# A change to a kernel

A Trainium2 kernel in raw Bass. Each change is traced through the code before it is run; then its result is given, and at the end why.

## The inputs

From the reference program:

~~~python
D_MODEL = 2048
BATCH = 1
SEQ = 512
DEPTH = 2
HEAD_DIM = 128
ROPE_DIM = HEAD_DIM // 4
ROPE_THETA = 500000.0
Q_BLOCK = 128
NSA_HEADS = 6
NSA_KV_HEADS = 2
NSA_GROUP = NSA_HEADS // NSA_KV_HEADS
CMP_LEN = 32
CMP_STRIDE = 16
SLC_LEN = 64
SLC_TOPK = 16
WINDOW = 512
FORCE_BONUS = 1.0e4
GDN_HEADS = 6
GDN_CONV = 4
GDN_CHUNK = 64
SB_HEADS = 4
NSA_W = NSA_HEADS * HEAD_DIM
KV_W = NSA_KV_HEADS * HEAD_DIM
GDN_W = GDN_HEADS * HEAD_DIM
SB_W = SB_HEADS * HEAD_DIM
MIX_W = NSA_W + GDN_W + SB_W
IN_SPLITS = (NSA_W, KV_W, KV_W, KV_W, KV_W, KV_W, KV_W, 3 * NSA_HEADS, NSA_W,
             3 * GDN_W, GDN_HEADS, GDN_HEADS, GDN_W,
             SB_W, SB_W, SB_W, SB_W)
IN_COLS = sum(IN_SPLITS)
DEEPNORM_ALPHA = (2 * DEPTH) ** 0.25
DEEPNORM_BETA = (8 * DEPTH) ** -0.25
LN_EPS = 1e-5
RMS_EPS = 1e-6
NEG_INF = -1e30
kernel_name = 'hybrid_nsa_gdn_stickbreak_trunk'
~~~

The reference program's inputs, by name, type and shape:

~~~text
x: float32 [1, 512, 2048]
c: float32 [1, 2048]
positions: int32 [1, 512]
w_mod: float32 [2, 2048, 6144]
b_mod: float32 [2, 6144]
w_in: float32 [2, 2048, 8222]
w_out: float32 [2, 2048, 2048]
ln_g: float32 [2, 2048]
ln_b: float32 [2, 2048]
cmp_pe_k: float32 [2, 32, 128]
cmp_pe_v: float32 [2, 32, 128]
cmp_w1_k: float32 [2, 4096, 128]
cmp_w2_k: float32 [2, 128, 128]
cmp_w1_v: float32 [2, 4096, 128]
cmp_w2_v: float32 [2, 128, 128]
gdn_conv_w: float32 [2, 4, 2304]
gdn_a_log: float32 [2, 6]
gdn_dt_bias: float32 [2, 6]
gdn_norm_g: float32 [2, 128]
~~~

## The kernel

This version passes the check below. Parts that the changes do not touch are left out, as marked.

~~~python
from contextlib import ExitStack
import numpy as np
import concourse.bass as bass
from concourse import mybir
F32 = mybir.dt.float32
F32R = mybir.dt.float32r
I32 = mybir.dt.int32
ALU = mybir.AluOpType
ACT = mybir.ActivationFunctionType
AX = mybir.AxisListType.X
P = 128
DEPTH, SEQ, DM, HD = 2, 512, 2048, 128
# ... lines 13 to 29 left out
KT = DM // P
TT = SEQ // P
NS = 4
HALF = 8 * P
N_SMALL = 30
MIX_T = (NSA_W + GDN_W + SB_W) // P
SMALL_HALVES = 4
# ... lines 37 to 62 left out
        counts = [3] * 4 + [0] * 6 + [1] * 8 + [0] * 2 + [2, 1, 2, 1] * 2
    elif l < DEPTH - 1:
        counts = [1, 1, 2, 2] + [1] * 6 + [2, 2] + [1] * 6 + [0] * 2 + [2, 1, 1, 1] * 2
    else:
        counts = [int(j < 4 or 10 <= j < 16 or 20 <= j < 26) for j in range(2 * GROUP_TILES)]
    mods, m = [], 0
    for n in counts:
        mods.append(list(range(m, m + n)))
        m += n
    return mods
ORDER_C = mixed(range(GROUP_TILES), 0)
ORDER_MODS = [[order_group(l, g) for g in range(KVH)] for l in range(DEPTH)]
ORDER_D = {4: (0,), 5: (1,), 6: (2,), 7: (3,), 8: (4, 5), 9: (6, 7)}
ORDER_SIDE = [[[[("D", d) for d in ORDER_D.get(j, ())] + [("M", m) for m in mods[j]] for j in range(2 * GROUP_TILES)]
# ... lines 77 to 83 stand in the diff
    for j in range(2 * tiles):
        n = mods * (j + 1) // (2 * tiles) - m - (tiles == 2 and mods > 0 and j < 3)
        items += [("C", *divmod(j, 2))] + [("M", m + i) for i in range(n)]
        m += n
    return items
ORDER_SB = [[order_sb(len(tiles), 8 if l < DEPTH - 1 else 0) for tiles in SB_TILES] for l in range(DEPTH)]
def stream_index():
    keys = []
    for l in range(DEPTH):
        for g in range(KVH):
            for kind, *at in group_items(l < DEPTH - 1):
                keys.append(("mod", l + 1, g, *at) if kind == "M" else (kind, l, g, *at))
        lot, k = 0, 0
        for items in [FIRST_TILE] + [GDN_ITEMS] * GDN_H + [SB_ITEMS] * (SB_H - 2) + [SB_2_ITEMS, SB_3_ITEMS]:
            for kind, *at in items:
                keys.append(("mod", l, 2, at[0] + 2 * k) if kind == "M" else ("lot", l, lot + at[0], at[1]))
            lot += sum(item[0] == "C" for item in items) // 2
            k += sum(item[0] == "M" for item in items) // 2
        keys += [("out", l, n, k2) for n in range(TT) for k2 in range(KT // 2)]
    return {key: i for i, key in enumerate(keys)}
STREAM = stream_index()
def order_lots(l):
    keys, lot, k = [], 0, 0
    for items in [FIRST_TILE] + [GDN_ITEMS] * GDN_H + ORDER_SB[l]:
        for kind, *at in items:
            keys.append(("mod", l, 2, at[0] + 2 * k) if kind == "M" else ("lot", l, lot + at[0], at[1]))
        lot += sum(item[0] == "C" for item in items) // 2
        k += sum(item[0] == "M" for item in items) // 2
    return keys
LAYER_TILES = KVH * GROUP_TILES + (N_LOTS - 1) * LOT
# ... lines 114 to 124 stand in the diff
    return next(p for p, (_, end) in enumerate(PIECES) if k < end)
LAST_ORDER = (0, 1, 2, 3, 6, 7, 4, 5)
LATE = KT // 4
def out_order(n):
    return LAST_ORDER if n == TT - 1 else range(KT // 2)
def layout(l):
    group = len(ORDER_C)
    at, n = {"group": SMALL_HALVES, "group_len": group}, SMALL_HALVES + KVH * group
    at["first"] = n
    n += len(FIRST_TILE)
    at["gdn"] = n
    n += GDN_H * len(GDN_ITEMS)
    for h in range(SB_H):
        at[f"sb_{h}"] = n
# ... lines 139 to 186 left out
def build(nc, x, positions, c, b_mod, mod0, small_cols, stream, small, lns, const, out, where, layers=DEPTH):
    x_norm = nc.dram_tensor("x_norm", (TT, P, DM), F32, kind="Internal").ap()
    ctx = ExitStack()
    with ctx:
# ... lines 191 to 195 left out
        ring = sb("ring", [P, NS, HALF])
# ... lines 197 to 209 left out
        cact = sb("cact", [P, 2, KT])
# ... lines 211 to 228 left out
            at, n = SMALL_AT[name]
            return sm_all[:, at:at + n]
        w2 = small_part("w2").rearrange("p (a n) -> p a n", a=2)
        peT = small_part("pe").rearrange("p (a t) -> p a t", a=2)
        taps, gnorm = small_part("taps"), small_part("norm_g")
        ident, ones = C("ident"), C("ones")
        ln_before = small_part("ln_before").rearrange("p (a k) -> p a k", a=2)
        xres = arena[:, 0:16, :].rearrange("p (t a) b -> p t (a b)", t=TT)
        gateb = yT[:, 0:4, :].rearrange("p a b -> p (a b)")
        ln_gb = yT[:, 4:12, :].rearrange("p (a b) c -> p a (b c)", a=2)
        side = yT[:, 8:16, :].rearrange("p (a b) c -> p a (b c)", a=NS)
        acc0 = [acc[:, :], arena[:, 16:20, :].rearrange("p a b -> p (a b)")]
        mod_ring = yT[:, :, :].rearrange("p (a b) c -> p a (b c)", a=NS)
# ... lines 242 to 248 stand in the diff
        def tiles(ap):
            return ap.rearrange("p (t n) -> p t n", t=TT)
        def over(ap, shape):
            return ap.broadcast_to(shape)
        BIG, NARROW, LOWER = (P, TT, P), (P, TT, HALF_C), (HALF_C, TT, HALF_C)
        NW = TT * HALF_C
        TOP, LOW = slice(0, HALF_C), slice(HALF_C, P)
        def narrow(ap):
            return ap[:, 0:NW].rearrange("p (t n) -> p t n", t=TT)
        def own(ap, half):
            at = (TOP, LOW)[half]
            return tiles(ap)[at, :, at]
        def cross(ap):
# ... lines 262 to 267 left out
        early_dst = [v_raw[0], v_raw[1], kS, szq[1], kW, qT[1]]
# ... lines 269 to 275 left out
        def S(name):
            if name not in semaphores:
                semaphores[name] = ctx.enter_context(nc.semaphore(name))
            return semaphores[name]
# ... lines 280 to 290 left out
        CREDITS = {"mod_used": NS, "split_used": 2, "p_copied": 1, "rot_used": 1, "exp_done": 1,
# ... lines 292 to 295 left out
        for i in range(NS):
# ... lines 297 to 300 left out
        def after(name, n):
            return n + CREDITS.get(name, 0)
# ... lines 303 to 332 left out
        def split_of_group(l, g):
            return l * SPLITS + SMALL_HALVES + g * (2 * GROUP_TILES)
        def split_of_lot(l, n):
            return l * SPLITS + SMALL_HALVES + 2 * KVH * GROUP_TILES + (n - 1) * (2 * LOT)
        def turn_of_group(l, g):
            return (HALVES_AT[l] + LAYOUTS[l]["group"]) // NS + g * (LAYOUTS[l]["group_len"] // NS)
        def place(l, kind, p, more=0):
            at = HALVES_AT[l] + LAYOUTS[l][kind] + p
            return at % NS, at // NS + more
        def side_place(l, g, item):
            at = SIDE_AT[l] + SIDE[l][g].index(item)
            return at % NS, at // NS + g * (len(SIDE[l][g]) // NS)
        FIRST_SUMS = len(PIECES) - 2
        def mods_at(piece):
            return PIECES[piece][0] + piece + 1
        def z_at(k):
            return k + piece_of(k) + 2
        def mod_load(i):
            piece, n = (0, i) if i < 16 else (1 + (i - 16) // 8, (i - 16) % 8)
            rows = 2 if piece == 0 else 4
            part, j = divmod(n, KT // rows)
            return piece, 1 - part, rows, j * rows, slice(PIECES[piece][0] * P, PIECES[piece][1] * P)
        turn_of_out = [(HALVES_AT[l] + LAYOUTS[l]["out"]) // NS for l in range(DEPTH)]
        sums_before = [2 + l + 2 * min(l, DEPTH - 1) for l in range(DEPTH)]
        @block.sync
        def _(sp):
            sp.dma_start(cst[:, :], const).then_inc(S("const_in"), 16)
            sp.dma_start(cact[:, 1, :], c[0].rearrange("(p k) -> p k", k=KT)).then_inc(S("const_in"), 16)
            sp.dma_start(raw[0:32, 0, TAPS - 1:].bitcast(I32), positions.broadcast_to((32, SEQ)))\
                .then_inc(S("const_in"), 16)
            def load_mod(i):
                piece, part, rows, k, cols = mod_load(i)
                src = mod0[part * KT + k:part * KT + k + rows, :, cols].rearrange("a p n -> p a n")
                sp.wait_ge(S("mod_used"), i + 1)
                sp.dma_start(mod_ring[:, i % NS, :].rearrange("p (a n) -> p a n", a=rows), src)\
                    .then_inc(S(f"side_in{i % NS}"), 16)
            def load_x(piece):
                cols = slice(PIECES[piece][0] * P, PIECES[piece][1] * P)
                sp.dma_start(xres[:, :, cols], x[0].rearrange("(t p) n -> p t n", p=P)[:, :, cols]).then_inc(S("x_in"), 16)
            def load_early(j):
                slot = j % NS
                sp.wait_ge(S(f"raw_free{slot}"), j // NS + 1)
                if j in SMALL_LOADS:
                    sp.dma_start(ring[:, slot, 0:4 * N_SMALL], small_cols[0, SMALL_LOADS.index(j)])\
                        .then_inc(S(f"slot_in{slot}"), 16)
# ... lines 378 to 388 stand in the diff
                    load_x((4, 18, 25).index(i))
                if i == 14:
                    sp.dma_start(sm_all[:, :], small[0]).then_inc(S("small_in"), 16)
                for j in behind_mod.get(i, ()):
                    load_early(j)
            for j in range(10, EARLY_LOADS):
                load_early(j)
            for l in range(layers):
                for i in range(SMALL_HALVES if l else 0):
                    sp.wait_ge(S(f"raw_free{i}"), HALVES_AT[l] // NS + 1)
                    sp.dma_start(ring[:, i, 0:4 * N_SMALL], small_cols[l, i]).then_inc(S(f"slot_in{i}"), 16)
                def load(p, key):
                    slot, turn = (HALVES_AT[l] + p) % NS, (HALVES_AT[l] + p) // NS
                    sp.wait_ge(S(f"raw_free{slot}"), turn + 1)
# ... lines 403 to 412 left out
                for g in range(KVH):
                    early, issued = l == 0 and g == 0, 0
                    for j, item in enumerate(ORDER_C):
                        if early and j < 2 * EARLY:
                            continue
                        if early and j == 2 * EARLY:
                            sp.wait_ge(S("mod_used"), after("mod_used", 2 * KT))
                            for what in SIDE[l][g][0:NS]:
                                load_side(g, what)
                            issued = NS
# ... lines 423 to 426 left out
                        if early:
                            ahead = SIDE_AHEAD.get(j, ahead)
# ... lines 429 to 448 left out
        def _(pe):
# ... lines 450 to 472 left out
            def column_tile(tile, split, b, k0, k1):
                for k in range(k0, k1):
                    half, i = divmod(k, KT // 2)
                    if k == 0:
                        pe.wait_ge(S("p_copied"), tile)
                    if i == 0 or k == k0:
                        pe.wait_ge(S("split_ready"), split + half + 1)
                    hi, lo = (w[:, half, i * P:(i + 1) * P] for w in (w_hi, w_lo))
                    mm(PJ[b][:, :], hi, h_hi[:, k, :], start=(k == 0), stop=False)
                    mm(PJ[b][:, :], hi, h_lo[:, k, :], start=False, stop=False)
                    last = mm(PJ[b][:, :], lo, h_hi[:, k, :], start=False, stop=(k == KT - 1))
                    if i == KT // 2 - 1:
                        last.then_inc(S("split_used"), 1)
            def lot_products(l, h, fill, s):
                for i, k0, k1 in parts(fill, s):
                    column_tile(tile_of_lot(l, 1) + h * LOT + (i + 1), split_of_lot(l, 1) + h * (2 * LOT) + 2 * (i + 1),
                                (i + 1) % 2, k0, k1)
            def reduce_mod(sums, n):
                pe.wait_ge(S("mod_sum"), n + FIRST_SUMS)
                for k in range(KT):
                    last = mm(MB[:, k:k + 1], sums[:, k * P:(k + 1) * P], ones[:, 0:1], start=True, stop=True)
# ... lines 494 to 506 left out
            def reduce_piece(piece):
                first, end = PIECES[piece]
                pe.wait_ge(S("mod_sum"), piece + 1)
                if piece:
                    pe.wait_ge(S("z_ready"), z_at(first - 1))
                for part in range(2):
                    for k in range(first, end):
                        at = part * (end - first) + k - first
                        last = mm(XB[:, at:at + 1], acc0[part][:, k * P:(k + 1) * P], ones[:, 0:1], start=True, stop=True)
                last.then_inc(S("mod_done"), 1)
            def turn_x(k):
                piece = piece_of(k)
                if k > PIECES[piece][0]:
                    pe.wait_ge(S("z_ready"), z_at(k - 1))
                else:
                    pe.wait_ge(S("z_ready"), mods_at(piece))
                    pe.wait_ge(S("x_in"), (piece + 1) * 16)
                for t in range(TT):
                    last = tr(XB[:, t * P:(t + 1) * P], xres[:, t, k * P:(k + 1) * P], ident)
                last.then_inc(S("xT_done"), 1)
            def early_small(k):
                j, i = SMALL_LOADS[k // 4], k % 4
# ... lines 529 to 538 left out
            def early_tile(piece, tile, i0=0, i1=None):
                first, end = PIECES[piece]
                j, n = early_load(piece, tile), end - first
                i1 = n if i1 is None else i1
                opens, closes = (True, True) if piece == 0 else (tile % 2 == 0, tile % 2 == 1)
                if opens and i0 == 0:
                    pe.wait_ge(S("split_ready"), j + 1)
                for i in range(i0, i1):
                    k, at = first + i, (0 if piece == 0 else tile % 2 * SEQ) + i * P
                    hi, lo = (w[:, j % 2, at:at + P] for w in (w_hi, w_lo))
                    mm(EB[tile][:, :], hi, h_hi[:, k, :], start=(k == 0), stop=False)
                    mm(EB[tile][:, :], hi, h_lo[:, k, :], start=False, stop=False)
                    last = mm(EB[tile][:, :], lo, h_hi[:, k, :], start=False, stop=(k == KT - 1))
                if closes and i1 == n:
                    last.then_inc(S("split_used"), 1)
            reduce_piece(0)
            for k in range(8):
                turn_x(k)
                if k >= 3:
                    early_small(k - 3)
            for k in range(5, 8):
                early_small(k)
            for tile in range(3):
                early_tile(0, tile)
            reduce_piece(1)
# ... lines 564 to 586 stand in the diff
            early_tile(2, 1)
            small_turned(0)
            for tile in range(2, EARLY):
                early_tile(2, tile)
            for l in range(layers):
                if l:
                    pe.wait_ge(S("norm_act"), 3 * l)
                    pe.wait_ge(S("norm_dve"), l)
                for k in range(KT + LAG if l else 0):
                    if k < KT:
                        if k >= 4:
                            pe.wait_ge(S(("h_even", "h_odd")[k % 2]), l * (KT // 2) + k // 2 - 1)
                        for t in range(TT):
                            last = tr(XT[k % 4][:, t * P:(t + 1) * P], xres[:, t, k * P:(k + 1) * P], ident)
                        last.then_inc(S("xT_done"), 1)
                    if k >= LAG:
                        j = k - LAG
                        pe.wait_ge(S("h_ready"), l * KT + j + 1)
                        piece, i = divmod(j, KT // SMALL_HALVES)
                        if i == 0:
                            pe.wait_ge(S("split_ready"), l * SPLITS + piece + 1)
                        hi, lo = (w[:, piece % 2, i * N_SMALL:(i + 1) * N_SMALL] for w in (w_hi, w_lo))
# ... lines 609 to 614 left out
                def group(g):
                    G, early = l * KVH + g, l == 0 and g == 0
                    def load_tile(tile, k0=0, k1=KT):
                        column_tile(l * LAYER_TILES + g * GROUP_TILES + tile,
                                    split_of_group(l, g) + 2 * tile, tile % 2, k0, k1)
                    def copied(tile):
                        pe.wait_ge(S("p_copied"), after("p_copied", l * LAYER_TILES + g * GROUP_TILES + tile + 1))
                    def compress(d):
                        which, part = divmod(d, NS)
# ... lines 624 to 626 left out
                        pe.wait_ge(S(f"side_in{slot}"), (turn + (2 * KT // NS + 1)) * 16)
                        for i in range(CMP_LEN // NS):
                            t, strip = part * (CMP_LEN // NS) + i, i % NS * 32
                            last = mm(TB[which][strip:strip + N_CMP, 0:HD],
                                      blocks_kv[which][:, t * N_CMP:(t + 1) * N_CMP],
                                      side[:, slot, i * HD:(i + 1) * HD],
                                      start=(part == 0 and i < NS), stop=(part == NS - 1 and i >= CMP_LEN // NS - NS))
                        last.then_inc(S(f"side_free{slot}"), 1)
                    def load_and_compress(tile):
                        for half in range(2):
                            load_tile(tile, half * (KT // 2), (half + 1) * (KT // 2))
                            for d in ORDER_D[2 * tile + half]:
                                compress(d)
                    def turn_v(which, src):
                        pe.wait_ge(S("cmp_parts"), G * 2 + which + 1)
                        transposes(TB[which], src).then_inc(S("vT_done"), 1)
                    def hidden():
                        pe.wait_ge(S("cmp_parts"), G * 2 + 2)
                        for which in range(2):
                            last = mm(hid_sum[:, which, :], cmp_part[:, which, :], C("sum4"), start=True, stop=True)
                        last.then_inc(S("hidT_done"), 1)
                    def second_product():
                        pe.wait_ge(S("hidT_ready"), G + 1)
                        mm(SB_[0][:, 0:N_CMP], w2[:, 0, :], cmpb[:, 2, 0:N_CMP], start=True, stop=True)
# ... lines 651 to 661 stand in the diff
                        load_tile(6, KT // 2, KT)
                        compress(2)
                        compress(3)
                        load_tile(7, 0, KT // 4)
                        turn_v(0, early_dst[3])
                        compress(4)
                        compress(5)
                        load_tile(7, KT // 4, KT // 2)
                        compress(6)
                        compress(7)
                        load_tile(7, KT // 2, 3 * KT // 4)
                        hidden()
                        turn_v(1, early_dst[5])
                        load_tile(7, 3 * KT // 4, 7 * KT // 8)
                        second_product()
                        load_tile(7, 7 * KT // 8, KT)
                    else:
                        if g == 0:
                            load_tile(0, 0, 3)
                            small_turned(l)
                            load_tile(0, 3, KT // 2)
                            gate_sums(l, SB_[0])
                            load_tile(0, KT // 2, KT)
                        else:
                            load_tile(0)
                        load_tile(1)
# ... lines 688 to 690 left out
                        copied(3)
                        turn_v(0, v_raw[0])
                        load_tile(5, 0, KT // 2)
                        hidden()
                        load_tile(5, KT // 2, KT)
                        load_tile(6, 0, KT // 2)
                        copied(5)
                        turn_v(1, v_raw[1])
                        second_product()
                        load_tile(6, KT // 2, KT)
                        load_tile(7)
                    for r in range(GROUP):
# ... lines 703 to 710 left out
                        for s in range(NSA_STEPS):
                            if l < DEPTH - 1 and r == GROUP - 1 and s == NSA_STEPS - 1:
                                reduce_mod(acc, g + (sums_before[l] + 1))
                            for i, k0, k1 in parts(nsa_fill, s):
                                load_tile(8 + 2 * r + i, k0, k1)
# ... lines 716 to 768 left out
                def delta(h, first, last):
# ... lines 770 to 772 left out
                    for s in range(GDN_STEPS):
# ... lines 774 to 807 left out
                        if s == REC - 3:
                            pe.wait_ge(S("gdn_T"), D * 2 * len(LEVELS) + 2 * len(LEVELS))
                            for t in range(TT):
                                made = mm(narrow(TB[1])[LOW, t, :], lastT[:, t, :], inv_n[TOP, t, :], start=True, stop=True)
                            made.then_inc(S("gdn_CT"), 1)
                            for t in range(TT):
                                for rows in (TOP, LOW):
                                    made = mm(narrow(SB_[0])[rows, t, :], inv_n[rows, t, :], ident[rows, rows], start=True, stop=True)
                            made.then_inc(S("gdn_TCT"), 1)
                        if s == REC - 2:
                            pe.wait_ge(S("gdn_lv"), D * N_LEVELS + N_LEVELS)
                            pe.wait_ge(S("gdn_Tt"), D * 3 + 1)
                            for t in range(TT):
                                made = mm(narrow(SB_[0])[TOP, t, :], lv_n[LOW, t, :], own(inv_T, 1)[:, t, :],
                                          start=True, stop=True)
                            made.then_inc(S("gdn_TCT"), 1)
# ... lines 824 to 829 left out
                        if REC <= s < GDN_STEPS - 1:
# ... lines 831 to 846 left out
                            else:
# ... lines 848 to 850 left out
                                made = mm(OB[:, at], vnew[:, i % 2, :], A(16)[:, at], start=False, stop=True)
                                if i == TT - 1:
                                    made.then_inc(S("gdn_o"), 1)
                        if s == GDN_STEPS - 1 and last:
                            tail(h)
                for part, k, end in (("norm_k", 0, 4), ("decay", 4, 6), (None, 6, KT)):
                    column_tile(tile_of_lot(l, 1), split_of_lot(l, 1), 0, k, end)
# ... lines 858 to 864 left out
                def stick(h):
                    B = l * SB_H + h
                    last_head = h == SB_H - 1
                    for s in range(SB_STEPS):
                        for i, k0, k1 in parts(sb_fill[h], s):
                            head, tile = SB_TILES[h][i]
                            column_tile(tile_of_lot(l, GDN_H + head) + tile, split_of_lot(l, GDN_H + head) + 2 * tile,
# ... lines 872 to 874 left out
                        if s == (2 if last_head else 0):
                            pe.wait_ge(S("p_copied"), after("p_copied", tile_of_lot(l, GDN_H + h) + 3))
# ... lines 877 to 885 left out
                        if 1 <= s <= TT:
# ... lines 887 to 889 left out
                            run, own_at, past_at = TB[0], slice(j * P, (j + 1) * P), slice((j + 1) * P, SEQ)
                            if s > 1:
                                pe.wait_ge(S("sb_arg"), B * TT + s - 1)
                                mm(run[:, past_at], C("cumul"), A(9 + j + 1)[:, 0:w - P],
                                   start=False, stop=True, skip_group_check=True)
                                mm(run[:, past_at], C("after"), A(9 + j)[:, P:w],
                                   start=False, stop=True, skip_group_check=True)
                            mm(run[:, own_at], C("after"), A(9 + j)[:, 0:P],
# ... lines 898 to 914 left out
                for n in range(TT):
                    outs = (bank[2:6], ODD)[n % 2]
# ... lines 917 to 955 left out
        def _(act):
            def fn(*args, **kw):
                made = act.activation(*args, **kw)
                act.drain()
                return made
            def copy_tile(split, dst, b, scale=1.0):
                act.wait_ge(S("split_used"), after("split_used", split))
                fn(dst, PJ[b][:, :], ACT.Copy, scale=scale).then_inc(S("p_copied"), 1)
# ... lines 964 to 975 left out
            fn(cact[:, 0, :], cact[:, 1, :], ACT.Tanh, scale=0.5).then_inc(S("act_ready"), 1)
# ... lines 977 to 981 left out
            for piece, (first, end) in enumerate(PIECES):
                n = end - first
                act.wait_ge(S("mod_done"), piece + 1)
                fn(h_mod[:, 0, first:end], XB[:, n:2 * n], ACT.Identity, bias=1.0)
                fn(h_mod[:, 1, first:end], XB[:, 0:n], ACT.Copy).then_inc(S("z_ready"), 1)
                for k in range(first, end):
# ... lines 988 to 990 left out
                    fn(zbuf(k), XB[:, :], ACT.Identity, scale=h_mod[:, 0, k:k + 1], bias=h_mod[:, 1, k:k + 1])\
# ... lines 992 to 995 left out
            def early_copy(tile):
                copied_at = early_load(len(PIECES) - 1, tile) + 1
                act.wait_ge(S("split_used"), after("split_used", copied_at))
                fn(early_dst[tile], EB[tile][:, :], ACT.Copy).then_inc(S("p_copied"), 1)
            for l in range(layers):
# ... lines 1001 to 1012 left out
                small_at = l * SPLITS + SMALL_HALVES if l else SMALL_LOADS[-1] + 1
# ... lines 1014 to 1028 left out
                if l == 0:
                    for tile in range(2, EARLY):
# ... lines 1031 to 1042 left out
                def group(g):
# ... lines 1044 to 1046 left out
                    def copy_group(tile, dst, scale=1.0):
                        copy_tile(split_of_group(l, g) + (2 * tile + 2), dst, tile % 2, scale)
                    def copy_z(tile, H):
                        act.wait_ge(S("split_used"), after("split_used", split_of_group(l, g) + (2 * tile + 2)))
# ... lines 1051 to 1053 left out
                        act.drain().then_inc(S("p_copied"), 1)
                        act.sem_inc(S("z_tanh"), 1)
                    def copy_parts(which):
                        slot, turn = side_place(l, g, ("D", which * NS + NS - 1))
                        act.wait_ge(S(f"side_free{slot}"), after(f"side_free{slot}", turn + 1))
                        fn(cmp_part[:, which, :], TB[which][:, 0:HD], ACT.Copy).then_inc(S("cmp_parts"), 1)
                    def swap_halves(j, x, n):
                        act.wait_ge(S("rot_used"), after("rot_used", G * 6 + j))
                        for half in range(2):
                            act.dma_start(rope_a[half * ROPE_HALF:(half + 1) * ROPE_HALF, 0:n],
                                          x[(1 - half) * ROPE_HALF:(2 - half) * ROPE_HALF, 0:n]).then_inc(S("rot_done"), 16)
                    def swap_copied(j, x, tile):
                        act.wait_ge(S("p_copied"), after("p_copied", l * LAYER_TILES + g * GROUP_TILES + tile + 1))
                        swap_halves(j, x, SEQ)
                    def copy_v(which, dst):
                        act.wait_ge(S("vT_done"), G * 2 + which + 1)
                        fn(dst, TB[which][:, :], ACT.Copy).then_inc(S("v_ready"), 1)
                    def hidden_tanh():
                        act.wait_ge(S("hidT_done"), G + 1)
# ... lines 1073 to 1079 stand in the diff
                        swap_copied(2, qT[0], 6)
                        copy_parts(1)
                        hidden_tanh()
                    else:
                        copy_group(0, v_raw[0])
                        copy_group(1, v_raw[1])
                        copy_group(2, kS)
                        swap_copied(0, kS, 2)
                        copy_parts(0)
                        copy_group(3, v_raw[0])
                        copy_group(4, kW)
                        copy_parts(1)
                        swap_copied(1, kW, 4)
                        copy_v(0, vS)
                        hidden_tanh()
                        copy_group(5, v_raw[1])
# ... lines 1096 to 1102 left out
                    if not early:
                        copy_group(6, qT[0], -SCALE)
                        swap_copied(3, qT[0], 6)
                    copy_z(7, G * GROUP)
                    for r in range(GROUP):
                        H = G * GROUP + r
                        for s in range(NSA_STEPS):
                            for i in ended(nsa_fill, s):
                                if r == GROUP - 1:
                                    copy_tile(split_of_group(l, g) + (26 + 2 * i), raw[
                                        :, bass.ds(g * 2 + i, 1), TAPS - 1:].rearrange("p a n -> p (a n)"), i)
                                else:
                                    if i == 0:
                                        copy_group(8 + 2 * r, qT[(r + 1) % 2], -SCALE)
# ... lines 1117 to 1278 left out
                for j in range(LATE, KT // 2):
                    p = HALVES_AT[l] + LAYOUTS[l]["out"] + (TT - 1) * (KT // 2) + j
                    act.wait_ge(S(f"slot_in{p % NS}"), (p // NS + 1) * 16)
                    act.wait_ge(S("split_used"), after("split_used", base + j - LATE + 1))
                    fn(late_half(0, j), ring[:, p % NS, :], ACT.Copy).then_inc(S("late_hi"), 1)
# ... lines 1284 to 1301 left out
        def _(pool):
# ... lines 1303 to 1315 left out
            M, Ad = ALU.mult, ALU.add
# ... lines 1317 to 1322 left out
            for i, phase in enumerate((np.pi / 2, 0.0)):
                r = rope_cs[:, i, :]
                ts(n, angle, float(1 / two_pi), float(phase / two_pi), M, Ad)
                ts(n, n, 12582912.0, None, Ad)
                ts(n, n, 12582912.0, None, ALU.subtract)
                for step, c_ in enumerate((c1, c2, c3)):
                    ts(part, n, -c_, None, M)
                    pool.tensor_tensor(r, part, angle if step == 0 else r, Ad)
                    pool.drain()
                ts(r, r, float(phase), None, Ad)
# ... lines 1333 to 1341 left out
                    pool.tensor_tensor(w_lo[:, par, at], ring[:, slot, at], w_hi[:, par, at].bitcast(F32),
                                       ALU.subtract)
                pool.drain().then_inc(S("split_ready"), 1)
                pool.sem_inc(S(f"raw_free{slot}"), 1)
            def low_of_h(k):
                pool.wait_ge(S("h_hi_ready"), k + 1)
                pool.tensor_tensor(h_lo[:, k, :], zbuf(k), h_hi[:, k, :].bitcast(F32), ALU.subtract)
                pool.drain().then_inc(S("h_ready"), 1)
            def split_items(items, l, kind, n, more=0, first=0):
                done = first
                for p, item in enumerate(items):
                    if item[0] == "C" and p >= first:
                        slot, turn = place(l, kind, p, more)
                        split(slot, turn, n + done, done % 2)
# ... lines 1356 to 1362 stand in the diff
                        split(j % NS, j // NS, j, j % 2, 4 * N_SMALL if j in SMALL_LOADS else HALF)
                else:
                    for i in range(SMALL_HALVES):
                        split(i, HALVES_AT[l] // NS, l * SPLITS + i, i % 2, 4 * N_SMALL)
                for g in range(KVH):
                    split_items(ORDER_C, l, "group", split_of_group(l, g),
                                g * (LAYOUTS[l]["group_len"] // NS), 0 if l or g else 2 * EARLY)
                n1 = split_of_lot(l, 1)
                split_items(FIRST_TILE, l, "first", n1)
                for h in range(GDN_H):
                    split_items(GDN_ITEMS, l, "gdn", h * (2 * LOT) + (n1 + 2), h * (len(GDN_ITEMS) // NS))
                for h in range(SB_H):
                    head, tile = SB_TILES[h][0]
                    split_items(ORDER_SB[l][h], l, f"sb_{h}", split_of_lot(l, GDN_H + head) + 2 * tile)
                for n in range(TT):
                    for k2 in range(KT // 2 if n < TT - 1 else LATE):
                        split(k2 % NS, n * (KT // 2 // NS) + (turn_of_out[l] + k2 // NS),
                              n * (KT // 2) + (split_of_lot(l, N_LOTS) + k2), k2 % 2)
                for j in range(LATE, KT // 2):
                    pool.wait_ge(S("late_hi"), l * (KT // 2 - LATE) + j - LATE + 1)
                    hi, lo = late_half(0, j), late_half(1, j)
                    for i in range(0, HALF, SEQ):
                        pool.tensor_tensor(lo[:, i:i + SEQ], ring[:, j % NS, i:i + SEQ],
                                           hi[:, i:i + SEQ].bitcast(F32), ALU.subtract)
                    pool.drain().then_inc(S("split_ready"), 1)
                    pool.sem_inc(S(f"raw_free{j % NS}"), 1)
        @block.vector
        def _(dve):
            def drained(op):
                def run(*args, **kw):
                    made = op(*args, **kw)
                    dve.drain()
                    return made
                return run
            tt, ts, stt, cp, reduce, reciprocal, bn_stats, bn_aggr, fill, shuffle = map(drained, (
                dve.tensor_tensor, dve.tensor_scalar, dve.scalar_tensor_tensor, dve.tensor_copy,
                dve.tensor_reduce, dve.reciprocal, dve.bn_stats, dve.bn_aggr, dve.memset, dve.stream_shuffle))
            M, Ad, Su, Mx = ALU.mult, ALU.add, ALU.subtract, ALU.max
            sync = dve.drain
            for sums in acc0:
                fill(sums, 0.0).then_inc(S("acc_zero"), 1)
            dve.wait_ge(S("const_in"), 48)
            dve.wait_ge(S("pool_ready"), 1)
            dve.wait_ge(S("act_ready"), 1)
            stt(cact[:, 1, :], cact[:, 0, :], 1.0, cact[:, 1, :], Ad, M)
            ts(cact[:, 1, :], cact[:, 1, :], 0.5, None, M)
            cp(mask_r[:, 0, :], ident)
            cp(mask_r[:, 1, :], C("causal"))
            def rope(j_count, x32, n, at):
                dve.wait_ge(S("rot_done"), (j_count + 1) * 32)
                tt(rope_b[:, 0:n], x32, rope_cs[:, 0, at], M)
                tt(rope_a[:, 0:n], rope_a[:, 0:n], rope_cs[:, 1, at], M)
                tt(x32, rope_a[:, 0:n], rope_b[:, 0:n], Ad).then_inc(S("roped"), 1)
                dve.sem_inc(S("rot_used"), 1)
            dve.wait_ge(S("bmod_in"), 32)
            for i in range(2 * KT):
                piece, part, rows, k, cols = mod_load(i)
# ... lines 1420 to 1426 stand in the diff
            def add_mods(l, g, j, first=0, end=None):
                for m in ORDER_MODS[l][g][j][first:end]:
                    if m == 0:
                        dve.wait_ge(S("bmod_in"), (sums_before[l] + 1 + (g if l < DEPTH - 1 else 0)) * 16)
                    slot, turn = side_place(l, g, ("M", m))
                    sums = acc[:, m % 2 * HALF:(m % 2 + 1) * HALF]
                    k = m // 2 + (0 if l < DEPTH - 1 else g * (KT // 2))
                    dve.wait_ge(S(f"side_in{slot}"), (turn + (2 * KT // NS + 1)) * 16)
                    stt(sums, side[:, slot, :], cact[:, 1, k:k + 1], sums, M, Ad).then_inc(S(f"side_free{slot}"), 1)
            dve.wait_ge(S("mod_done"), len(PIECES))
            fill(acc[:, :], 0.0).then_inc(S("acc_zero"), 1)
            for j in range(4):
                add_mods(0, 0, j)
            dve.wait_ge(S("act_ready"), 2)
            def add_mod(m, items, l, kind, more=0, k_first=0):
# ... lines 1442 to 1446 left out
                stt(part, ring[:, slot, :], cact[:, 1, k], part, M, Ad).then_inc(S(f"raw_free{slot}"), 1)
            for l in range(layers):
                has_next = l < DEPTH - 1
                dve.wait_ge(S("small_in"), l * 16 + 16)
                if l:
                    stt(h_mod[:, 0, :], modT[:, 1, :], 1.0, ln_before[:, 0, :], Ad, M)
                    stt(h_mod[:, 1, :], modT[:, 1, :], 1.0, ln_before[:, 1, :], Ad, M)
                    tt(h_mod[:, 1, :], h_mod[:, 1, :], modT[:, 0, :], Ad)
                for k in range(KT + 2 if l else 0):
                    if k < KT and k % 2 == 0:
                        dve.wait_ge(S("xT_done"), l * KT + k + 1)
                        ts(A(16 + k % 4), XT[k % 4][:, :], h_mod[:, 0, k:k + 1], h_mod[:, 1, k:k + 1], M, Ad)\
# ... lines 1459 to 1468 left out
                tt(ga, small[:, :, 24:30], over(small_part("dt_bias").unsqueeze(1), small_shape), Ad).then_inc(S("ga_ready"), 1)
                ts(gates[:, :, :], th[:, :, 0:18], 0.5, 0.5, M, Ad)
                ts(coef[:, 1, :, :], th[:, :, 18:24], 0.5, 0.5, M, Ad)
# ... lines 1472 to 1474 left out
                stt(sp_, ga, 0.0, ln, Mx, Ad)
                ts(coef[:, 2, :, :], coef[:, 1, :, :], 0.5, None, M)
                stt(coef[:, 0, :, :], sp_, -1.0, over(ea[:, :].unsqueeze(1), small_shape), M, M).then_inc(S("g_ready"), 1)
                dve.wait_ge(S("gc_done"), l + 1)
                gc = coef[:, 3, :, :].rearrange("p t h -> p (t h)")
                sums_of_g = SB_[0] if l else XB
# ... lines 1481 to 1491 left out
                def group(g):
# ... lines 1493 to 1498 left out
                    for which in range(2):
                        if not early:
                            add_mods(l, g, 1 + which)
                        dve.wait_ge(S("p_copied"), after("p_copied", l * LAYER_TILES + g * GROUP_TILES + which + 1))
                        src = v_raw[which]
                        windows = bass.AP(src.tensor, src.offset, [src.ap[0], [1, CMP_LEN], [CMP_STRIDE, N_CMP]])
                        tt(blocks_kv[which][:, 0:CMP_LEN * N_CMP].rearrange("p (t n) -> p t n", n=N_CMP), windows,
                           over(peT[:, which, :].unsqueeze(2), (P, CMP_LEN, N_CMP)), Ad).then_inc(S("blocks_ready"), 1)
                    first = CMP_LEN - 1
                    cmp_at = slice(first, first + (N_CMP - 1) * CMP_STRIDE + 1, CMP_STRIDE)
                    def hidden_silu():
                        dve.wait_ge(S("cmp_tanh"), G + 1)
                        stt(cmpb[:, 2:4, 0:N_CMP], hid_tanh, 1.0, hid_sum, Ad, M).then_inc(S("hidT_ready"), 1)
# ... lines 1512 to 1535 left out
                    def silu_z(H, dst):
                        dve.wait_ge(S("z_tanh"), H + 1)
                        stt(dst, z_tanh, 1.0, z_raw, Ad, M).then_inc(S("sz_ready"), 1)
                    for r in range(GROUP):
                        H = G * GROUP + r
                        for s in range(NSA_STEPS):
                            if s == 0:
# ... lines 1543 to 1546 left out
                                stt(cmp_s, scores, -1.0, C("cmp_add").rearrange("p (t n) -> p t n", t=TT), M, Ad)\
# ... lines 1548 to 1552 left out
                                reduce(sm, cmp_s, AX, Ad)
# ... lines 1554 to 1590 left out
                        stt(yT[:, bass.ds(g * GROUP + r, 1), :].rearrange("p a n -> p (a n)"), OB[:, :], 0.5,
# ... lines 1592 to 1598 left out
                def first_conv(k):
# ... lines 1600 to 1605 left out
                    else:
                        stt(A(12), raw[:, 0, k:k + SEQ], conv_h[:, k, 1:2], A(12), M, Ad)
# ... lines 1608 to 1613 left out
                stt(A(0), A(13), 1.0, A(12), Ad, M).then_inc(S("gdn_silu"), 1)
                if not has_next:
                    sync().then_inc(S("mod_sum"), 1)
                def conv(h, src, dst, part, first, end):
                    if first == 0:
                        dve.wait_ge(S("p_copied"), after("p_copied", tile_of_lot(l, h) + src + 1))
                    for k in range(first, end):
# ... lines 1621 to 1623 left out
                        else:
                            stt(A(dst), x_, tap, A(dst), M, Ad)
# ... lines 1626 to 1628 left out
                def front(h, part):
# ... lines 1630 to 1645 left out
                    if part == "silu_k":
                        dve.wait_ge(S("gdn_tanh"), F * 2 + 1)
                        stt(A(0), A(2), 1.0, A(0), Ad, M).then_inc(S("gdn_silu"), 1)
                    if part == "silu_q":
                        dve.wait_ge(S("gdn_tanh"), F * 2 + 2)
                        stt(A(7), A(3), 1.0, A(7), Ad, M).then_inc(S("gdn_silu"), 1)
# ... lines 1652 to 1665 left out
                def both_squares(h):
                    dve.wait_ge(S("gdn_qsq"), l * GDN_H + h + 1)
                    dve.wait_ge(S("gdn_osq"), l * GDN_H + h + 1)
                    tt(A(13), A(13), A(15), Ad).then_inc(S("gdn_both_sq"), 1)
                def tail(h):
                    dve.wait_ge(S("gdn_ro"), l * GDN_H + h + 1)
                    tt(A(13), OB[:, :], A(15), M)
                    stt(yT[:, h + NSA_H, :], A(13), gnorm, A(19), M, M).then_inc(S("y_ready"), 1)
                def delta(h, first, last):
# ... lines 1675 to 1685 left out
                    reduce(base_l, A(11).rearrange("p (t b n) -> p t n b", t=TT, n=BASE), AX, Ad)
# ... lines 1687 to 1718 left out
                    stt(A(10), A(5), 1.0, A(10), Ad, M).then_inc(S("gdn_v"), 1)
# ... lines 1720 to 1735 left out
                    stt(A(19), A(18), 1.0, raw[:, 3, TAPS - 1:], Ad, M).then_inc(S("raw_used3"), 1)
# ... lines 1737 to 1739 left out
                    for i in range(TT):
                        dve.wait_ge(S("rec_kv"), D * 4 + i + 1)
                        end = (i + 1) * P - 1
                        stt(state[:, :], state[:, :], A(4)[:, end:end + 1], TB[i % 2][:, 0:HD], M, Ad)\
# ... lines 1744 to 1761 left out
                def stick(h):
                    last = h == SB_H - 1
                    B = l * SB_H + h
                    for i in range(2):
                        dve.wait_ge(S("p_copied"), after("p_copied", tile_of_lot(l, GDN_H + h) + i + 1))
# ... lines 1767 to 1774 left out
                    def silu_of_z():
                        dve.wait_ge(S("sb_ztanh"), B + 1)
                        stt(A(3), A(4), 1.0, raw[:, 3, TAPS - 1:], Ad, M).then_inc(S("raw_used3"), 1)
                    if h < SB_H - 2:
                        silu_of_z()
                    for s in range(TT + 1):
# ... lines 1781 to 1785 left out
                        if s < TT:
                            j, w = TT - 1 - s, (s + 1) * P
                            dve.wait_ge(S("sb_ln"), B * TT + s + 1)
                            stt(A(9 + j)[:, 0:w], SB_[s % 2][:, 0:w], 0.0, A(5 + s % 2)[:, 0:w], Mx, Ad)
# ... lines 1790 to 1814 left out
                    stt(at, OB[:, :], 0.5, A(3), M, M).then_inc(S("y_ready"), 1)
# ... lines 1816 to 1821 left out
                for n in range(TT):
                    dve.wait_ge(S("gate_done"), 2 * l + 1 + n // 2)
                    ts(gateb[:, n * SEQ:(n + 1) * SEQ], ODD[n][:, :], 1.0, None, Ad)
                sync().then_inc(S("gate_ready"), 1)
                def put_out(t):
# ... lines 1827 to 1829 left out
                    for part in (slice(0, DM),) if t < TT - 1 else (slice(0, HALF), slice(HALF, DM)):
                        x_ = xres[:, t, part]
                        stt(x_, x_, meanvar[:, t, 0:1], ln_gb[:, 0, part], Su, M)
                        stt(x_, x_, tiny[:, 20 + t:21 + t], ln_gb[:, 1, part], M, Ad).then_inc(S("dve_out"), 1)
                for n in range(TT):
                    outs, cols = (bank[2:6], ODD)[n % 2], slice(n * SEQ, (n + 1) * SEQ)
                    dve.wait_ge(S(f"xo_in{n}"), 16 + l * 48)
                    if l:
                        g_, b_ = (raw[:, n % 2 * 2 + a, TAPS - 1:] for a in range(2))
                        for t in range(TT):
                            dve.wait_ge(S("split_ready"), split_of_lot(l, N_LOTS) + n * (KT // 2) + t + 3)
                            tt(xres[:, t, cols], xres[:, t, cols], g_, M)
                            tt(xres[:, t, cols], xres[:, t, cols], b_, Ad)
                        dve.sem_inc(S("lnb_used"), 1)
                    for t in range(TT):
# ... lines 1845 to 1850 left out
                        stt(x_, x_, ALPHA, A(16 + t), M, Ad)
# ... lines 1852 to 1876 left out
    def part(l, first, items, k_first=0):
# ... lines 1878 to 1908 left out
    before = [np.roll(v, 1, 0).reshape(DEPTH, KT, P).swapaxes(1, 2) for v in (ln_g, ln_b)]
# ... lines 1910 to 1914 left out
def kernel(x, c, positions, w_mod, b_mod, w_in, w_out, ln_g, ln_b, cmp_pe_k, cmp_pe_v, cmp_w1_k,
# ... lines 1916 to 1931 left out
    args = [nc.dram_tensor(n, a.shape, mybir.dt.from_np(a.dtype), kind="ExternalInput").ap()
# ... lines 1933 to 1937 left out
~~~

## The check

Each version is built for the chip and then run in the instruction-level simulator with its race detector on. The run must end, and the outputs must be finite and agree with the reference within bounds. A version can fail by a data race, a semaphore race, a deadlock, NaN or inf, wrong values, a read of memory that it has not written, or a refusal by the build. The simulator fills memory that was never written with NaN and refuses most reads of bytes that still belong to an earlier tile.

## Change 1, to the kernel above

~~~diff
--- before.py
+++ after.py
@@ -77,7 +77,7 @@
                for mods in ORDER_MODS[l]] for l in range(DEPTH)]
 SIDE = [[sum(side, []) for side in ORDER_SIDE[l]] for l in range(DEPTH)]
 SIDE_AT = [KVH * sum(len(side[0]) for side in SIDE[:l]) for l in range(DEPTH)]
-SIDE_AHEAD = {12: 7, 13: 10, 14: 13, 15: 16, 16: 18, 17: 22}
+SIDE_AHEAD = {8: 7, 9: 10, 10: 12, 11: 12, 12: 12, 13: 13, 14: 14, 15: 16, 16: 18, 17: 22}
 SB_TILES = [[(1, 1), (1, 2), (1, 3)], [(2, 0), (2, 1), (2, 2)], [(2, 3), (3, 0), (3, 1)], [(3, 2), (3, 3)]]
 def order_sb(tiles, mods):
     items, m = [], 0
@@ -114,11 +114,11 @@
 OUT_HALVES = 2 * KT
 BASE = 16
 LEVELS = (16, 32)
-EARLY = 6
+EARLY = 4
 PIECES = ((0, 8), (8, 12), (12, 16))
 LAST_PIECE = PIECES[-1][0]
 EARLY_LOADS = SMALL_HALVES + 2 * EARLY
-SMALL_LOADS = (0, 1, 8, 12)
+SMALL_LOADS = (0, 1, 6, 9)
 def early_load(piece, tile):
     return 2 + tile if piece == 0 else SMALL_LOADS[piece + 1] + 1 + tile // 2
 def piece_of(k):
@@ -242,7 +242,7 @@
         bank = [ctx.enter_context(nc.psum_tensor(f"bank{i}", [P, SEQ], F32)) for i in range(8)]
         PJ, SB_, TB, OB, MB = bank[0:2], bank[2:4], bank[4:6], bank[6], bank[7]
         XT = [bank[4], bank[5], bank[2], bank[3]]
-        XB, EB = bank[4], [bank[0], bank[1], bank[2], bank[3], bank[5], bank[6]]
+        XB, EB, MODS = bank[4], bank[0:4], bank[5:7]
         ODD = [bank[0], bank[1], bank[6], bank[7]]
         def A(i, parts=P):
             return arena[0:parts, i, :]
@@ -378,11 +378,11 @@
                 elif j < SMALL_LOADS[2]:
                     sp.dma_start(ring[:, slot, :], stream[STREAM[("C", 0, 0, j - 2, 0)]]).then_inc(S(f"slot_in{slot}"), 16)
                 else:
-                    pair, quarter = divmod(j - SMALL_LOADS[2], 4)[::-1]
+                    pair, quarter = divmod(j - SMALL_LOADS[2], 3)[::-1]
                     first, cols = STREAM[("C", 0, 0, 2 * (pair - 1), 0)] + 1, slice(quarter * SEQ, (quarter + 1) * SEQ)
                     src = stream[first:first + 4].rearrange("(a b) p n -> b p a n", b=2)[0][:, :, cols]
                     sp.dma_start(ring[:, slot, :].rearrange("p (a n) -> p a n", a=2), src).then_inc(S(f"slot_in{slot}"), 16)
-            behind_mod = {6: (0,), 8: (1,), 10: (2,), 12: (3,), 20: (4, 5), 24: (6,), 26: (7,), 28: (8,), 30: (9,)}
+            behind_mod = {6: (0,), 8: (1,), 10: (2,), 12: (3,), 20: (4, 5), 24: (6, 7), 28: (8,), 30: (9,)}
             for i in range(2 * KT):
                 load_mod(i)
                 if i in (4, 18, 25):
@@ -564,23 +564,14 @@
             for i in range(4):
                 turn_x(8 + i)
                 early_tile(0, 3, 2 * i, 2 * i + 2)
-            early_tile(0, 4)
-            early_tile(0, 5)
             for k in range(8, 12):
                 early_small(k)
             early_tile(1, 0)
             early_tile(1, 1)
             reduce_piece(2)
-            early_tile(1, 2)
-            turn_x(12)
-            early_tile(1, 3, 0, 2)
-            turn_x(13)
-            early_tile(1, 3, 2, 4)
-            turn_x(14)
-            early_tile(1, 4, 0, 2)
-            turn_x(15)
-            early_tile(1, 4, 2, 4)
-            early_tile(1, 5)
+            for i in range(4):
+                turn_x(12 + i)
+                early_tile(1, 2 + i // 2, i % 2 * 2, i % 2 * 2 + 2)
             for k in range(12, 16):
                 early_small(k)
             early_tile(2, 0)
@@ -651,11 +642,11 @@
                         mm(SB_[1][0:N_CMP, 0:HD], cmpb[:, 3, 0:N_CMP], w2[:, 1, :],
                            start=True, stop=True).then_inc(S("cmp_done"), 1)
                     if early:
-                        pe.wait_ge(S("p_copied"), after("p_copied", 1))
-                        column_tile(0, split_of_group(0, 0) + 2 * EARLY, 0, 0, KT // 4)
+                        load_tile(4)
+                        load_tile(5, 0, KT // 2)
                         gate_sums(0, XB)
-                        column_tile(0, split_of_group(0, 0) + 2 * EARLY, 0, KT // 4, KT // 2)
-                        copied(EARLY - 1)
+                        load_tile(5, KT // 2, KT)
+                        load_tile(6, 0, KT // 2)
                         pe.wait_ge(S("gc_ready"), 1)
                         compress(0)
                         compress(1)
@@ -1073,7 +1064,9 @@
                         fn(hid_tanh, hid_sum, ACT.Tanh, scale=0.5).then_inc(S("cmp_tanh"), 1)
                     if early:
                         swap_copied(0, kS, 2)
+                        copy_group(4, early_dst[4])
                         swap_copied(1, kW, 4)
+                        copy_group(5, early_dst[5])
                         copy_group(6, qT[0], -SCALE)
                         copy_parts(0)
                         copy_v(0, vS)
@@ -1356,7 +1349,7 @@
                         done += 1
             for l in range(layers):
                 if l == 0:
-                    lows_ahead_of = {2: range(0, 4), 3: range(4, 8), 7: range(8, 12), 12: range(12, 16)}
+                    lows_ahead_of = {2: range(0, 4), 3: range(4, 8), 8: range(8, 12), 11: range(12, 16)}
                     for j in range(EARLY_LOADS):
                         for k in lows_ahead_of.get(j, ()):
                             low_of_h(k)
@@ -1420,7 +1413,12 @@
                 sums, w = acc0[part][:, cols], 4 * SEQ // rows
                 dve.wait_ge(S(f"side_in{i % NS}"), (i // NS + 1) * 16)
                 for a in range(rows):
-                    made = stt(sums, mod_ring[:, i % NS, a * w:(a + 1) * w], cact[:, 1, k + a:k + a + 1], sums, M, Ad)
+                    w_a, c_a = mod_ring[:, i % NS, a * w:(a + 1) * w], cact[:, 1, k + a:k + a + 1]
+                    if piece == 0:
+                        made = stt(sums, w_a, c_a, sums, M, Ad)
+                    else:
+                        run = MODS[part][:, :]
+                        made = stt(run if k + a < KT - 1 else sums, w_a, c_a, run if k + a else sums, M, Ad)
                 made.then_inc(S("mod_used"), 1)
                 if i in (15, 23, 31):
                     sync().then_inc(S("mod_sum"), 1)
~~~

### Trace

1. The hunks in order.
 - `SIDE_AHEAD` gains keys 8 to 11 and changes 12 to 14: how far SP runs ahead with the `side` slots.
 - `EARLY` 6→4 and `SMALL_LOADS` (0,1,6,9), so `EARLY_LOADS` = 4+8 = 12: ring slots, `split_ready`, `split_used`.
 - `EB` shrinks to banks 0-3; `MODS` names banks 5 and 6.
 - `load_early` divides by 3; `behind_mod` moves load 7 behind mod 24.
 - PE drops early tiles 4 and 5 and interleaves `turn_x(12..15)` with tiles 2 and 3.
 - PE's early group runs `load_tile(4)`, `load_tile(5)` and half of tile 6 before compression; two `p_copied` waits go.
 - ACT adds `copy_group(4)` and `copy_group(5)`.
 - Pool moves its `low_of_h` groups to before splits 8 and 11.
 - DVE keeps the running sums of pieces 1 and 2 in `MODS`.

2. Numbering. `early_load(0,t)` gives 2..5. Piece 1 gives 7+t//2 = 7,8; piece 2 gives 10,11. In `load_early`, j=7 has divmod(1,3)=(0,1), reversed to pair 1, quarter 0; j=8 gives pair 2, quarter 0; j=10 and 11 give pairs 1 and 2, quarter 1. `first` is the second half of tile 0 or tile 2, and `(a b)` with b=2 picks the second halves of both tiles. Each load is 2×512 = 1024 columns = `HALF`. `behind_mod` covers 0..9 and `range(10, EARLY_LOADS)` covers 10 and 11. Closed.

3. Hand-over to the ordinary loads. SP skips `j < 2 * EARLY` = 8. C8 stands at 4+8=12: slot 0, turn 3, following early loads 0,4,8. Pool calls `split_items(..., 2 * EARLY)`, so `done` starts at 8, split 12, parity 0. PE's tile 4 uses `split_of_group + 8` = 12. All agree.

4. SP blocking. Load 6 waits for split 2, load 7 for split 3, load 8 for split 4, load 9 for split 5. Could a load wait on a mod queued behind it? Split 3 needs two uses (through `early_small(7)`), which need only piece 0's mods. Split 5 needs four uses, through tile (0,1), before `reduce_piece(1)`. Split 4 needs three. None needs mods 24..31. Loads 10 and 11 follow all mods. Closed.

5. Pool against PE. With two credits, split j needs j-1 uses. PE closes uses in order: 0,1 small; 2,3,4 tiles 0-2; 5 tile 3; 6 small; 7 tiles (1,0),(1,1); 8 tiles (1,2),(1,3); 9 small; 10; 11. Split 7 needs use 5, closed after `turn_x(11)`; only then come lows 8..11. `turn_x(11)` waits for z(10), so z(8..10) must be made before low 8. Likewise split 10 needs use 8, after `turn_x(15)`, hence z(14) before low 12. Does ACT's `zbuf(k)` reuse hold this up? `zbuf`'s depth and the lines before its write are left out. With four buffers, z(10) needs low 6 and z(14) needs low 10, both done. With two it would stall. The earlier order before split 2 already needs z(5) while lows stop at 3, so the depth is at least two. The printed lines show no stall. `early_small(8)` needs low 8, after split 7, which waits only for earlier PE work. Tile (1,2) waits for split 8, which needs use 6, after lows 8..11. No cycle is shown.

6. PE early tiles. The loop gives tile 2 halves (0,2),(2,4), then tile 3. Tile 2 opens with `split_ready` 9, tile 3 closes at i1=4=n. Start stays at k=0 only and each tile owns a bank, so no group's `first_mm` clears another's bits. Piece 2 follows `early_small(12..15)`, which needs the lows. Closed.

7. DVE sums. For pieces 1 and 2, rows=4, w=512, and `cols` is 4×128=512, matching `MODS[part]`. At k+a=0: input `sums`, output `run`. For 1..14: both `run`. At 15: input `run`, output `sums`. Each part's loads run j=0..3 in order, so each bank is written before it is read, and piece 2 starts afresh. The add order is unchanged. Legality: the Trainium skill's PSUM page allows a VectorE instruction one PSUM tensor input and 4-byte PSUM writes; here in0 is SBUF, in1 PSUM, fp32. `stt` is drained each time, which closes the same-engine read after write. `mod_used` comes from the last, and `mod_sum` still from a drain.

8. Banks 5 and 6. Does anyone else touch them meanwhile? The old `EB` held 5 and 6 from `early_tile(0, 4)` on, so the small sums and turns interleaved from there lay elsewhere; `XB` is bank 4. PE's next printed bank 5 write is `compress(4)`, after `reduce_piece(2)` waited on `mod_sum` 3, behind all DVE writes. `OB` comes later still. Closed.

9. Removed waits. `column_tile` waits `p_copied >= tile` with one credit. Tile 4 (bank 0) thus has three copies behind it, 0..2; tile 5 (bank 1) four; tile 6 (bank 0) five, including `copy_group(4)`; tile 7 six. Hence PE knows every `EB` bank is copied before `compress(0)`. Bank 4 stays guarded by `gc_ready`.

10. ACT order. `copy_group(4)` waits for 14 uses, C9 finished, bank 0, into `early_dst[4]`=`kW`; then `swap_copied(1, kW, 4)` waits for five copies. `copy_group(5)` waits for 16 uses, bank 1, into `early_dst[5]`, before `copy_parts(1)`, on whose signal `turn_v(1)` waits. Cycle? `gate_sums` follows half of tile 5, which needs only early copies 0..3; tile 6 needs copy 4, not copy 5. `swap_copied(1)` needs rope 0 on DVE, after the gates. PE's tile 5 finish does not wait on it. No cycle.

11. Side loads. By `counts` and `ORDER_D`, items 0..11 are M0..M11, 12..19 D0..D7, 20 and on M12 onward. Ahead 12 at j=10 lets DVE finish M11 before its gate work; item 11 needs M7 freed. D0 and D1 come at ahead 13 and 14, needing M8 and M9. Ahead 16 (D2,D3) needs M10,M11. Ahead 18 (D4,D5) needs D0,D1 freed, which PE does after half of tile 6, whose C12 is already issued. Ahead 22 needs D2..D5 freed, all before `compress(6)` or the first use of C17. If a load precedes the side items, C14 needs split C10, hence C8's use; C16 needs C12's split and C10's use; C17 needs C11's use: all earlier on PE. Closed.

12. Weighing. The riskiest new access is DVE's running sum in banks 5 and 6; `pe.wait_ge(S("mod_sum"), piece + 1)` and the shortened `EB` close it. The remaining doubt is the unseen `zbuf` depth in step 5, a possible hang. Nothing printed fails, so a pass is expected.

Verdict before the run: it passes the check (chance of passing: 80 in 100).

### Result

The version passed the check. It also gave the right result on a Trainium2 chip.

## Why change 1 passed

A near version deadlocked:

~~~text
DeadlockException: Deadlock detected!
simulate(): machine quiescent with 42 timeline(s) still parked — deadlock:
  core 0 I-13945: parked on SemWait { wait: SyncWait { sync_type: semaphore, id: 101, ant_name: Some("split_used"), wait_mode: sem_ge_imm, wait_value: Some(12), wait_reg: None }, receive_overhead_ns: 4 }
  core 0 I-1440: parked on SemWait { wait: SyncWait { sync_type: semaphore, id: 152, ant_name: Some("h_ready"), wait_mode: sem_ge_imm, wait_value: Some(13), wait_reg: None }, receive_overhead_ns: 29 }
~~~

From that version to this one:

~~~diff
--- before.py
+++ after.py
@@ -1350,5 +1350,5 @@
             for l in range(layers):
                 if l == 0:
-                    lows_ahead_of = {2: range(0, 4), 3: range(4, 8), 7: range(8, 12), 12: range(12, 16)}
+                    lows_ahead_of = {2: range(0, 4), 3: range(4, 8), 8: range(8, 12), 11: range(12, 16)}
                     for j in range(EARLY_LOADS):
                         for k in lows_ahead_of.get(j, ()):
~~~

`EARLY = 4` makes `EARLY_LOADS = SMALL_HALVES + 2 * EARLY` 12, so Pool's `for j in range(EARLY_LOADS)` ends at j = 11. `lows_ahead_of.get(j, ())` silently ignores any later key. The version holds because its last key is 11: `low_of_h(12)` to `low_of_h(15)` run before split 11. That is also early enough: split 11 waits for ten uses, the tenth closed by `early_small(15)`, which needs those lows, and split 10 needs only nine.

The near version keeps key 12, which was reachable when `EARLY` was 6 and `EARLY_LOADS` 16. With 12 loads the last four lows are never issued there, so `h_ready` stops at 12. The wait for `h_ready` 13 is likely PE's in `early_small(12)`. PE has then closed nine uses, which with two credits gives `split_used` 11; Pool's split 11 waits for 12. The rule comes from the code; the message's two values fit it.

Key 8 instead of 7 is not what cured the hang: the near version had already reached twelve lows. In this version lows 8 to 11 follow split 7 and still precede split 8, which needs `early_small(11)`.

The trace in hindsight. The forecast was right. Step 5 decided it: it placed low 12 after split 10 and traced the uses around it. It did not test the keys of `lows_ahead_of` against `range(EARLY_LOADS)`, where the near version broke, and step 12 ranked the `MODS` sums as riskiest instead. Recounted: split 7 needs six uses, split 10 nine, tile 4 three copies, `copy_group(4)` 14 uses; all agree. Step 5 left the `zbuf` depth open on left-out lines; the pass shows the depth suffices for this order. Step 8 partly guessed where the small sums lie, and step 11 rested on a left-out SP order; the passing run reported no conflict or stall from either.

To carry over. When a change shortens an unrolled loop, test every key of each table looked up by its index against the new range, since `.get(j, ())` drops an unreachable key without an error. Then check that the moved signals still precede the first wait that depends on them.
